# A change to a kernel

A Trainium2 kernel in Tile. Each change is traced through the code before it is run; then its result is given, and at the end why.

## The inputs

From the reference program:

~~~python
D_MODEL = 1024
BATCH = 1
SEQ = 512
DEPTH = 2
N_MIXERS = 2
S5_GROUP = 16
S5_GROUPS = D_MODEL // S5_GROUP
S5_STATE = 64
N_HEADS = 16
HEAD_DIM = D_MODEL // N_HEADS
IDX_HEADS = 8
IDX_DIM = 64
TOPK_MAX = 256
Q_BLOCK = 128
ROPE_THETA = 10000.0
D_FF = ((8 * D_MODEL // 3 + 255) // 256) * 256
N_S5 = (DEPTH + 1) // 2
N_DSA = DEPTH // 2
DSA_PROJ = 3 * D_MODEL + IDX_HEADS * IDX_DIM + IDX_DIM + IDX_HEADS
EPS = 1e-6
kernel_name = 'hybrid_s5_dsa_swiglu_trunk'
_drawn_inputs = setup_inputs
def setup_inputs(seed: int = 0) -> dict:
    key = jax.random.key(seed)
    ks = jax.random.split(key, 20)
    f32 = jnp.float32
    nrm = lambda k, shape, s: jax.random.normal(k, shape, f32) * s
    x = jax.random.normal(ks[0], (BATCH, SEQ, D_MODEL), f32)
    n_idx = jnp.arange(S5_STATE, dtype=f32)
    s5_lambda_re = -0.5 + nrm(ks[1], (N_S5, S5_GROUPS, S5_STATE), 0.01)
    s5_lambda_im = math.pi * n_idx[None, None, :] + nrm(ks[2], (N_S5, S5_GROUPS, S5_STATE), 0.01)
    s5_log_dt = jax.random.uniform(ks[3], (N_S5, S5_GROUPS), f32, math.log(1e-3), math.log(1e-1))
    s5_b_re = nrm(ks[4], (N_S5, S5_GROUPS, S5_STATE, S5_GROUP), (2 * S5_GROUP) ** -0.5)
    s5_b_im = nrm(ks[5], (N_S5, S5_GROUPS, S5_STATE, S5_GROUP), (2 * S5_GROUP) ** -0.5)
    s5_c_re = nrm(ks[6], (N_S5, S5_GROUPS, S5_GROUP, S5_STATE), (2 * S5_STATE) ** -0.5)
    s5_c_im = nrm(ks[7], (N_S5, S5_GROUPS, S5_GROUP, S5_STATE), (2 * S5_STATE) ** -0.5)
    s5_d = nrm(ks[8], (N_S5, D_MODEL), 1.0)
    s5_w_glu = nrm(ks[9], (N_S5, D_MODEL, 2 * D_MODEL), D_MODEL ** -0.5)
    dsa_w_in = nrm(ks[10], (N_DSA, D_MODEL, DSA_PROJ), D_MODEL ** -0.5)
    dsa_q_norm = 1.0 + nrm(ks[11], (N_DSA, HEAD_DIM), 0.02)
    dsa_k_norm = 1.0 + nrm(ks[12], (N_DSA, HEAD_DIM), 0.02)
    dsa_w_o = nrm(ks[13], (N_DSA, D_MODEL, D_MODEL), D_MODEL ** -0.5)
    ffn_w_gate_up = nrm(ks[14], (DEPTH, D_MODEL, 2 * D_FF), D_MODEL ** -0.5)
    ffn_w_down = nrm(ks[15], (DEPTH, D_FF, D_MODEL), D_FF ** -0.5)
    norm_mix = 1.0 + nrm(ks[16], (DEPTH, D_MODEL), 0.02)
    norm_ffn = 1.0 + nrm(ks[17], (DEPTH, D_MODEL), 0.02)
    return {'x': x, 's5_lambda_re': s5_lambda_re, 's5_lambda_im': s5_lambda_im, 's5_log_dt': s5_log_dt,
            's5_b_re': s5_b_re, 's5_b_im': s5_b_im, 's5_c_re': s5_c_re, 's5_c_im': s5_c_im,
            's5_d': s5_d, 's5_w_glu': s5_w_glu, 'dsa_w_in': dsa_w_in, 'dsa_q_norm': dsa_q_norm,
            'dsa_k_norm': dsa_k_norm, 'dsa_w_o': dsa_w_o, 'ffn_w_gate_up': ffn_w_gate_up,
            'ffn_w_down': ffn_w_down, 'norm_mix': norm_mix, 'norm_ffn': norm_ffn}
def setup_inputs(seed=0):
    import zlib
    import numpy as np
    out = dict(_drawn_inputs(seed))
    spreads = {}
    factors = {'s5_lambda_re': 8.0, 'dsa_q_norm': 8.0, 'dsa_k_norm': 8.0, 'norm_mix': 2.902}
    for name, (base, spread) in spreads.items():
        noise = np.random.default_rng([zlib.crc32(name.encode()), seed]).standard_normal(out[name].shape)
        drawn = base * np.exp(spread * noise) if base else spread * noise
        out[name] = jnp.asarray(drawn.astype(out[name].dtype))
    for name, factor in factors.items():
        out[name] = (out[name] * factor).astype(out[name].dtype)
    return out
~~~

## The kernel

This version passes the check below. Parts that the changes do not touch are left out, as marked.

~~~python
from contextlib import ExitStack
import numpy as np
import concourse.bass as bass
import concourse.tile as tile
from concourse import mybir
from concourse.masks import make_identity
from concourse._compat import with_exitstack
F32 = mybir.dt.float32
F32R = mybir.dt.float32r
BF16 = mybir.dt.bfloat16
I32 = mybir.dt.int32
AF = mybir.ActivationFunctionType
ALU = mybir.AluOpType
AX = mybir.AxisListType
PSUM = bass.MemoryType.PSUM
P = 128
D = 1024
S = 512
KT = D // P
FF = 2816
FT = FF // P
EPS = 1e-6
TB = S // P
G = 64
H16 = 16
SP = 64
GP = G // 2
T8 = 8
NCH = S // T8
UN = 8
UGP = GP // UN
GLU_BLOCKS = (0, 0, 4, 4, 2, 2, 2, 2)
ROUND = 12582912.0
# ... lines 34 to 36 left out
EXPC = (1.9875691500e-4, 1.3981999507e-3, 8.3334519073e-3, 4.1665795894e-2, 1.6666665459e-1, 5.0000001201e-1)
TWO_PI = 0.6366197723675814
PIO2 = (1.5703125, 4.837512969970703125e-4, 7.549789948768648e-8)
SINC = (-1.9515295891e-4, 8.3321608736e-3, -1.6666654611e-1)
COSC = (2.443315711809948e-5, -1.388731625493765e-3, 4.166664568298827e-2)
NH = 16
HD = 64
IH = 8
TOPK = 128
FILL = -1.0e30
GONE = -3.0e38
NEG = 2.0**100
NA = 15
NB = 4
def rope_consts():
    inv = (10000.0 ** (-np.arange(0, HD, 2) / HD)).astype(np.float32)
    ang = np.arange(S, dtype=np.float32)[:, None] * inv[None, :]
    cos = np.cos(ang).astype(np.float32)
    sin = np.sin(ang).astype(np.float32)
    return np.concatenate([cos, cos, -sin, sin], axis=1)
class Small:
    def __init__(self, eng, pool, shape, tag):
        self.eng, self.pool, self.shape, self.tag, self.n = eng, pool, list(shape), tag, 0
    def new(self, dt=F32):
        self.n += 1
        return self.pool.tile(self.shape, dt, name=f"{self.tag}{self.n}")
    def tt(self, a, b, op, out=None):
        out = self.new() if out is None else out
        self.eng.tensor_tensor(out, a, b, op=op)
        return out
    def mul(self, a, b, out=None):
        return self.tt(a, b, ALU.mult, out)
    def add(self, a, b, out=None):
        return self.tt(a, b, ALU.add, out)
    def sub(self, a, b, out=None):
        return self.tt(a, b, ALU.subtract, out)
    def ts(self, a, s1, s2, op0, op1=None, out=None):
        out = self.new() if out is None else out
        if op1 is None:
            self.eng.tensor_scalar(out, a, s1, None, op0=op0)
        else:
            self.eng.tensor_scalar(out, a, s1, s2, op0=op0, op1=op1)
        return out
    def stt(self, a, s, b, op0, op1, out=None):
        out = self.new() if out is None else out
        self.eng.scalar_tensor_tensor(out, a, s, b, op0=op0, op1=op1)
        return out
    def exp(self, x, out=None):
        x = self.ts(x, -87.0, 88.0, ALU.max, ALU.min)
        n = self.ts(x, LOG2E, ROUND, ALU.mult, ALU.add)
        self.ts(n, -ROUND, None, ALU.add, out=n)
        r = self.stt(n, -LN2_HI, x, ALU.mult, ALU.add, x)
        self.stt(n, -LN2_LO, r, ALU.mult, ALU.add, r)
        ni = self.new(I32)
        self.eng.tensor_scalar(ni, n, 8388608.0, 127.0 * 8388608.0, op0=ALU.mult, op1=ALU.add)
        q = self.ts(r, EXPC[0], None, ALU.mult, out=n)
        for cf in EXPC[1:] + (1.0,):
            self.stt(q, cf, r, ALU.add, ALU.mult, q)
        return self.stt(q, 1.0, ni.bitcast(F32), ALU.add, ALU.mult, out)
    def cos_sin(self, th):
# ... lines 97 to 114 left out
        self.ts(k, 1.0, None, ALU.add, out=k)
# ... lines 116 to 123 left out
        return self.sub(c, t, c), self.add(s2, t2, s2)
    def cmul(self, ar, ai, br, bi, outr, outi, tmp):
        t1, t2, t3, t4 = tmp
        self.mul(ar, br, t1)
        self.mul(ai, bi, t2)
        self.mul(ar, bi, t3)
        self.mul(ai, br, t4)
        return self.sub(t1, t2, outr), self.add(t3, t4, outi)
class Trunk:
    def __init__(self, tc, ctx):
        self.tc, self.nc = tc, tc.nc
        nc = tc.nc
        self.cp = ctx.enter_context(tc.tile_pool(name="const", bufs=1))
        self.xp = ctx.enter_context(tc.tile_pool(name="xp", bufs=1))
        self.hp = ctx.enter_context(tc.tile_pool(name="hp", bufs=1))
        self.wp = ctx.enter_context(tc.tile_pool(name="wp", bufs=3))
        self.ap = ctx.enter_context(tc.tile_pool(name="ap", bufs=1))
        self.tp = ctx.enter_context(tc.tile_pool(name="tp", bufs=2))
        self.pp = ctx.enter_context(tc.tile_pool(name="pp", bufs=4, space=PSUM))
        self.ident = self.cp.tile([P, P], F32, name="ident")
        make_identity(nc, self.ident)
        self.ones = self.cp.tile([P, P], F32, name="ones")
        nc.vector.memset(self.ones, 1.0)
        self.mean = self.cp.tile([P, 1], F32, name="mean")
        nc.vector.memset(self.mean, 1.0 / D)
        self.mhalf = self.cp.tile([P, 8], F32, name="mhalf")
# ... lines 150 to 152 left out
    def slot(self, tag, shape, name, dt=F32):
        return self.ap.tile(shape, dt, name=name, tag=tag)
    def scratch(self, k, shape, name, dt=F32):
        return self.xp.tile(shape, dt, name=name, tag=f"x{k}")
    def hslot(self, k, shape, name, dt=F32):
        return self.hp.tile(shape, dt, name=name, tag=f"h{k}")
    def tmp(self, tag, name=None):
        bufs = dict(A=2, B=2, ssq=1)[tag]
        return self.tp.tile([P, S], F32, name=name or tag, tag=tag, bufs=bufs)
    def acc(self, which=None):
        if which is None:
            self.turn = 1 - self.turn
            which = self.turn
        return self.pp.tile([P, S], F32, name=f"acc{which}", bufs=2)
    def tr(self):
        return self.pp.tile([P, S], F32, name="tr", bufs=2)
    def lg(self):
        return self.pp.tile([P, S], F32, name="lg", bufs=2)
    def wblock(self, src, nk, cols, lo_engine=None):
        nc = self.nc
        raw_t = self.wp.tile([P, KT * P], F32, name="w_raw", bufs=2)
        hi_t = self.wp.tile([P, KT * P], F32R, name="w_hi", bufs=3)
        lo_t = self.wp.tile([P, KT * P], F32R, name="w_lo", bufs=3)
# ... lines 176 to 184 left out
    def mm3(self, out, whi, wlo, xx, start, stop):
        mm = self.nc.tensor.matmul
        mm(out, lhsT=whi, rhs=xx[:, 0], start=start, stop=False)
        mm(out, lhsT=whi, rhs=xx[:, 1], start=False, stop=False)
        mm(out, lhsT=wlo, rhs=xx[:, 0], start=False, stop=stop)
    def norm_split(self, gain):
        nc = self.nc
        h = []
        ssq = self.tmp("ssq")
        for k in range(KT):
            hk = self.hslot(k, [P, 2, S], f"h{k}", F32R)
            nc.scalar.activation(hk[:, 0], self.x[k], AF.Copy, scale=gain[:, k : k + 1])
            nc.vector.scalar_tensor_tensor(
                hk[:, 1], self.x[k], gain[:, k : k + 1], hk[:, 0], op0=ALU.mult, op1=ALU.subtract)
            if k == 0:
                nc.scalar.activation(ssq, self.x[k], AF.Square)
            else:
                sq = self.tmp("A", "sq")
                nc.scalar.activation(sq, self.x[k], AF.Square)
                nc.vector.tensor_tensor(ssq, ssq, sq, op=ALU.add)
            h.append(hk)
        pr = self.tr()
        for t in range(TB):
            nc.tensor.matmul(pr[:, t : t + 1], lhsT=ssq[:, t * P : (t + 1) * P], rhs=self.mean, start=True, stop=True)
        ms = self.cp.tile([P, TB], F32, name="ms")
        nc.vector.tensor_scalar(ms, pr[:, :TB], EPS, None, op0=ALU.add)
        rt = self.cp.tile([P, TB], F32, name="rt")
        nc.gpsimd.tensor_tensor(rt, ms, self.mhalf[:, :TB], op=ALU.pow)
        return h, rt
    def rinv_bcast(self, rt):
        nc = self.nc
        diag = self.tmp("A", "diag")
        for t in range(TB):
            nc.vector.tensor_scalar(diag[:, t * P : (t + 1) * P], self.ident, rt[:, t : t + 1], None, op0=ALU.mult)
        pb = self.tr()
        nc.tensor.matmul(pb, lhsT=self.ones, rhs=diag, start=True, stop=True)
        rinv = self.tmp("ssq", "rinv")
        nc.vector.tensor_copy(rinv, pb)
        return rinv
    def ffn(self, gain, w_gu, w_dn):
# ... lines 225 to 235 left out
        for f in range(FT):
            ps = []
            for off in (0, FF):
# ... lines 239 to 242 left out
                ps.append(pt)
            g = self.tmp("A", "g")
            nc.vector.tensor_tensor(g, ps[0], rinv, op=ALU.mult)
            nc.scalar.activation(g, g, AF.Silu)
            u = self.tmp("B", "u")
            nc.vector.tensor_tensor(u, ps[1], rinv, op=ALU.mult)
            nc.vector.tensor_tensor(u, u, g, op=ALU.mult)
            if a[f][0] == "a":
                t = self.slot(f"a{f}", [P, 2, S], f"f{f}", F32R)
            else:
                _, i, j = a[f]
                if i not in big:
                    big[i] = self.slot(f"b{i}", [P, 2, 2, S], f"fb{i}", F32R)
                t = big[i][:, j]
            nc.scalar.activation(t[:, 0], u, AF.Copy)
            nc.vector.tensor_tensor(t[:, 1], u, t[:, 0], op=ALU.subtract)
            at.append(t)
        for d in range(KT):
# ... lines 261 to 269 left out
    def s5(self, gain_row, x_ap, lre, lim, ldt, b_re, b_im, c_re, c_im, d_ap, w_glu):
        nc = self.nc
        V, PL, AC, PE = nc.vector, nc.gpsimd, nc.scalar, nc.tensor
        ident = self.ident
        tc = self.tc
        wg = w_glu.rearrange("(k p) f -> p k f", p=P)
        st = ExitStack()
        sp = st.enter_context(tc.tile_pool(name="s5s", bufs=1, side="right"))
        U = [self.hslot(i, [P, 16, NCH], f"U{i}") for i in range(4)]
        def Ug(g):
            return U[g // 16][:, g % 16]
        hB = self.hslot(4, [P, 2, GP, H16], "hB")
        hC = self.hslot(5, [P, 2, GP, H16], "hC")
        Br, Bd, Bs = hB[:, 0], hB[:, 1], hC[:, 0]
        pst = [hC[:, 1].rearrange("p g h -> p (g h)").rearrange("p (k g) -> p k g", k=T8),
               self.tmp("ssq", "psti").rearrange("p (k g) -> p k g", k=T8)]
        Cst = self.hslot(6, [P, G, H16], "Cst")
        Csw = sp.tile([P, G, H16], F32, name="Csw")
        Dd = self.hslot(7, [P, D], "Dd")
        pwr = sp.tile([P, 9, GP], F32, name="pwr")
        pwi = sp.tile([P, 9, GP], F32, name="pwi")
        qr = sp.tile([P, T8, GP], F32, name="qr")
        qi = sp.tile([P, T8, GP], F32, name="qi")
        qs = sp.tile([P, T8, GP], F32, name="qs")
        ephr = sp.tile([P, 6, GP], F32, name="ephr")
        ephi = sp.tile([P, 6, 2, GP], F32, name="ephi")
        r8 = sp.tile([P, GP], F32, name="r8")
        lam = sp.tile([GP, 2, P], F32, name="lam")
        nc.sync.dma_start(out=lam[:, 0], in_=lre.rearrange("(gp g2) p -> gp (g2 p)", g2=2))
        nc.sync.dma_start(out=lam[:, 1], in_=lim.rearrange("(gp g2) p -> gp (g2 p)", g2=2))
        ldt2 = sp.tile([GP, 2], F32, name="ldt2")
        nc.sync.dma_start(out=ldt2, in_=ldt.rearrange("(gp g2) -> gp g2", g2=2))
        bst = []
        for i, a in enumerate((b_re, b_im)):
            t = self.slot(f"b{i}", [GP, P, H16], f"braw{i}")
            nc.sync.dma_start(out=t, in_=a.rearrange("(gp g2) p h -> gp (g2 p) h", g2=2))
            bst.append(t)
        xc = []
        xv = x_ap.rearrange("(c j) d -> c j d", j=T8)
        for j in range(T8):
            t = self.slot(f"a{j}", [NCH, D], f"xc{j}")
            nc.sync.dma_start(out=t, in_=xv[:, j])
            xc.append(t)
        gb = self.slot("a12", [P, GP, 2, H16], "gb")
        nc.sync.dma_start(out=gb.rearrange("p a b c -> p (a b c)"),
                          in_=gain_row.rearrange("(o d) -> o d", o=1).to_broadcast([P, D]))
        craw = self.slot("b2", [P, 8, 3, SP], "craw")
        for i, a in ((0, c_re), (1, c_im), (2, c_re)):
            nc.sync.dma_start(out=craw[:, :, i], in_=a.rearrange("g h p -> (g h) p").rearrange("(q r) p -> r q p", q=8))
        nc.sync.dma_start(out=Dd, in_=d_ap.rearrange("(o d) -> o d", o=1).to_broadcast([P, D]))
        sgn = sp.tile([P, 1], F32, name="sgn")
        V.memset(sgn[:SP], 1.0)
        V.memset(sgn[SP:], -1.0)
        ldb = sp.tile([GP, 2, SP], F32, name="ldb")
        V.tensor_copy(ldb, ldt2.unsqueeze(2).to_broadcast([GP, 2, SP]))
        pp = self.tr()
        PE.transpose(pp[:, 0:GP], lam[:, 0], ident[:GP, :GP])
        PE.transpose(pp[:, GP : 2 * GP], lam[:, 1], ident[:GP, :GP])
        PE.transpose(pp[:, 2 * GP : 3 * GP], ldb.rearrange("p a b -> p (a b)"), ident[:GP, :GP])
        prm = sp.tile([P, 3, GP], F32, name="prm")
        V.tensor_copy(prm.rearrange("p a b -> p (a b)"), pp[:, : 3 * GP])
        sm = Small(V, sp, [P, GP], "sm")
        cm = [sm.new() for _ in range(4)]
        lr, li = prm[:, 0], prm[:, 1]
        dt = sm.exp(prm[:, 2])
        er = sm.exp(sm.mul(lr, dt))
        co, si = sm.cos_sin(sm.mul(li, dt))
        V.memset(pwr[:, 0], 1.0)
        V.memset(pwi[:, 0], 0.0)
        ar = sm.mul(er, co, pwr[:, 1])
        ai = sm.mul(er, si, pwi[:, 1])
        den = sm.mul(lr, lr, cm[0])
        d2 = sm.mul(li, li, cm[1])
        a1 = sm.ts(ar, -1.0, None, ALU.add)
        rd = sm.add(den, d2, cm[2])
        V.reciprocal(rd, rd)
        fr = sm.mul(a1, lr)
        t1 = sm.mul(ai, li, cm[0])
        fi = sm.mul(ai, lr)
        t2 = sm.mul(a1, li, cm[1])
        sm.add(fr, t1, fr)
        sm.sub(fi, t2, fi)
        sm.mul(fr, rd, fr)
        sm.mul(fi, rd, fi)
        pwt = self.scratch(3, [P, 4, 4, GP], "pwt")
        for k0, n in ((1, 1), (2, 2), (4, 4)):
            sc = Small(V, sp, [P, n, GP], f"pw{n}_")
            tmp = [pwt[:, i, :n] for i in range(4)]
            mr = pwr[:, k0].unsqueeze(1).to_broadcast([P, n, GP])
            mi = pwi[:, k0].unsqueeze(1).to_broadcast([P, n, GP])
            sc.cmul(pwr[:, 1 : 1 + n], pwi[:, 1 : 1 + n], mr, mi,
                    pwr[:, k0 + 1 : k0 + 1 + n], pwi[:, k0 + 1 : k0 + 1 + n], tmp)
        sc = Small(V, sp, [P, T8, GP], "qf")
        qt = self.scratch(4, [P, 2, T8, GP], "qt")
        q3 = self.scratch(3, [P, 2, T8, GP], "q3")
        sc.cmul(pwr[:, 0:T8], pwi[:, 0:T8], fr.unsqueeze(1).to_broadcast([P, T8, GP]),
                fi.unsqueeze(1).to_broadcast([P, T8, GP]), qr, qi, [qt[:, 0], qt[:, 1], qs, q3[:, 0]])
        V.tensor_tensor(qs, qr, qi, op=ALU.add)
        bi = self.scratch(2, [P, GP, H16], "bi")
        for i, t in ((0, Br), (1, bi)):
            pb = self.tr()
            for h in range(H16):
                PE.transpose(pb[:, h * GP : (h + 1) * GP], bst[i][:, :, h], ident[:GP, :GP])
            for g2 in range(2):
                hs = slice(g2 * SP, (g2 + 1) * SP)
                V.tensor_tensor(t[hs], pb[hs].rearrange("p (h g) -> p g h", h=H16), gb[hs, :, g2], op=ALU.mult)
        V.tensor_tensor(Bs, Br, bi, op=ALU.add)
        V.tensor_tensor(Bd, bi, Br, op=ALU.subtract)
        e = er
        for i in range(3):
            e = sm.mul(e, e, r8 if i == 2 else e)
        sg = Small(PL, sp, [P, GP], "sg")
        cg = [sg.new() for _ in range(4)]
        for i in range(3):
            co, si = sg.cmul(co, si, co, si, ephr[:, 0] if i == 2 else co, ephi[:, 0, 1] if i == 2 else si, cg)
        for i in range(1, 6):
            sg.cmul(ephr[:, i - 1], ephi[:, i - 1, 1], ephr[:, i - 1], ephi[:, i - 1, 1], ephr[:, i], ephi[:, i, 1], cg)
        PL.tensor_scalar(ephi[:, :, 0], ephi[:, :, 1], -1.0, None, op0=ALU.mult)
        for q in range(0, 8, 4):
            for i, t in ((0, Cst), (1, Csw)):
                pc = self.tr()
                for k in range(4):
                    PE.transpose(pc[:, k * P : (k + 1) * P], craw[:, q + k, i : i + 2].rearrange("p a b -> p (a b)"), ident)
                AC.activation(t[:, q * 8 : (q + 4) * 8].rearrange("p g h -> p (g h)"), pc, AF.Copy, scale=sgn)
        for i in range(2):
            for g2 in range(2):
                src = slice(g2 * SP, (g2 + 1) * SP)
                dst = slice(i * SP, (i + 1) * SP)
                AC.activation(pst[0][dst, :, g2::2], pwr[src, 1 : 1 + T8], AF.Copy)
                AC.activation(pst[1][dst, :, g2::2], pwi[src, 1 : 1 + T8], AF.Copy, scale=(-1.0, 1.0)[i])
        V.tensor_tensor(Dd, Dd, gb.rearrange("p a b c -> p (a b c)"), op=ALU.mult)
        dv = Dd.rearrange("p (g h) -> p g h", h=H16)
        PL.affine_select(out=dv, in_=dv, compare_op=ALU.is_equal, fill=0.0, base=-(P - H16),
                         pattern=[[0, G], [-1, H16]], channel_multiplier=1)
        ss = sp.tile([NCH, T8], F32, name="ss")
        for j in range(T8):
            junk = self.slot("a14", [NCH, D], "junk")
            AC.activation(junk, xc[j], AF.Square, accum_out=ss[:, j : j + 1])
        V.tensor_scalar(ss, ss, 1.0 / D, EPS, op0=ALU.mult, op1=ALU.add)
        rj = sp.tile([NCH, T8], F32, name="rj")
        PL.tensor_tensor(rj, ss, self.mhalf[:NCH, :T8], op=ALU.pow)
        def tokens(q):
            xn = self.slot(("b0", "b1")[q % 2], [NCH, 8, T8, H16], "xn")
            for j in range(T8):
                i_ = xc[j][:, q * P : (q + 1) * P].rearrange("p (g h) -> p g h", h=H16)
                if j % 4:
                    AC.activation(xn[:, :, j], i_, AF.Copy, scale=rj[:, j : j + 1])
                else:
                    V.tensor_scalar(xn[:, :, j], i_, rj[:, j : j + 1], None, op0=ALU.mult)
            pu = self.tr()
            for g in range(8):
                PE.transpose(pu[:, g * NCH : (g + 1) * NCH], xn[:, g].rearrange("p j h -> p (j h)"), ident[:NCH, :NCH])
            AC.activation(U[q // 2][:, (q % 2) * 8 : (q % 2 + 1) * 8].rearrange("p g c -> p (g c)"), pu, AF.Copy)
        NG = UGP * 2 * H16
        MM = []
        CZ = []
        for i in range(2):
            m = self.slot(f"a{10 + i}", [P, T8, NG], f"M{i}")
            PL.memset(m, 0.0)
            MM.append(m)
            cz = sp.tile([P, 2, UGP, 2, H16], F32, name=f"Cz{i}")
            PL.memset(cz, 0.0)
            CZ.append(cz)
        RT = self.scratch(7, [P, 2, UGP, NCH], "RT")
        PL.memset(RT, 0.0)
        y = []
        sh4 = [P, UGP, T8, H16]
        def unit_tables(u):
            gs = slice(u * UGP, (u + 1) * UGP)
            def pw(t):
                return t[:, ::-1, gs].rearrange("p k g -> p g k").unsqueeze(3).to_broadcast(sh4)
            def tb(t):
                return t[:, gs].unsqueeze(2).to_broadcast(sh4)
            W = self.slot(f"a{8 + u % 2}", [P, 2, UGP, T8, H16], "W")
            k1 = self.scratch(0, sh4, "k1")
            k2 = self.scratch(1, sh4, "k2")
            V.tensor_tensor(k1, tb(Br), pw(qs), op=ALU.mult)
            V.tensor_tensor(k2, tb(Bs), pw(qi), op=ALU.mult)
            V.tensor_tensor(W[:, 0], k1, k2, op=ALU.subtract)
            V.tensor_tensor(k2, tb(Bd), pw(qr), op=ALU.mult)
            V.tensor_tensor(W[:, 1], k1, k2, op=ALU.add)
            WT = self.slot("a12", [P, 2, UGP, P], "WT")
            for i in range(2):
                pt = self.tr()
                for j in range(UGP):
                    PE.transpose(pt[:, j * P : (j + 1) * P], W[:, i, j].rearrange("p s h -> p (s h)"), ident)
                AC.activation(WT[:, i].rearrange("p a b -> p (a b)"), pt, AF.Copy)
            cz = CZ[u % 2]
            for i in range(2):
                for g2 in range(2):
                    AC.activation(cz[g2 * SP : (g2 + 1) * SP, i, :, g2],
                                  Cst[i * SP : (i + 1) * SP, u * 8 + g2 : u * 8 + 8 : 2], AF.Copy)
            pk = self.tr()
            for j in range(UGP):
                o = pk[:, j * 2 * H16 : (j + 1) * 2 * H16]
                for i in range(2):
                    PE.matmul(o, lhsT=W[:, i, j].rearrange("p s h -> p (s h)"),
                              rhs=cz[:, i, j].rearrange("p a b -> p (a b)"), start=i == 0, stop=i == 1)
            Kd = sp.tile([P, NG], F32, name="Kd", bufs=2)
            V.tensor_tensor(Kd, pk[:, :NG], Dd[:, u * NG : (u + 1) * NG], op=ALU.add)
            M = MM[u % 2]
            for i in range(T8):
                nc.sync.dma_start(out=M[0 : (i + 1) * H16, i], in_=Kd[(T8 - 1 - i) * H16 : P])
            E = self.tp.tile([P, 2, UGP, NCH], F32, name="E", tag="A")
            ES = self.tp.tile([P, 2, UGP, NCH], F32, name="ES", tag="B")
            PL.memset(E[:, 0, :, 0:1], 1.0)
            PL.memset(E[:, 1, :, 0:1], 0.0)
            for i in range(6):
                n = 1 << i
                sh = [P, 2, UGP, n]
                e1t = sp.tile([P, 2, UGP, NCH // 2], F32, name="e1")
                e2t = sp.tile([P, 2, UGP, NCH // 2], F32, name="e2")
                e1, e2 = e1t[:, :, :, :n], e2t[:, :, :, :n]
                mr = ephr[:, i, gs].unsqueeze(1).unsqueeze(3).to_broadcast(sh)
                mi = ephi[:, i, :, gs].unsqueeze(3).to_broadcast(sh)
                PL.tensor_tensor(e1, E[:, :, :, :n], mr, op=ALU.mult)
                PL.tensor_tensor(e2, E[:, ::-1, :, :n], mi, op=ALU.mult)
                PL.tensor_tensor(E[:, :, :, n : 2 * n], e1, e2, op=ALU.add)
            AC.activation(ES[:, 0], E[:, 1], AF.Copy)
            AC.activation(ES[:, 1], E[:, 1], AF.Copy, scale=-1.0)
            AC.activation(RT[:, u % 2, :, 1:], r8[:, gs].unsqueeze(2).to_broadcast([P, UGP, NCH - 1]), AF.Copy)
            return WT, M, E, ES
        def unit_scan(u, WT, M, E, ES):
            ps = self.lg()
            S4 = ps.rearrange("p (i g c) -> p i g c", i=2, g=UGP)
            for i in range(2):
                for j in range(UGP):
                    for g2 in range(2):
                        hs = slice(g2 * SP, (g2 + 1) * SP)
                        PE.matmul(S4[hs, i, j], lhsT=WT[:, i, j, hs], rhs=Ug((u * UGP + j) * 2 + g2),
                                  start=True, stop=True)
            sh = [P, 2, UGP, NCH]
            z1 = self.scratch(2, sh, "z1")
            z2 = self.scratch(3, sh, "z2")
            z = self.scratch(4, sh, "z")
            Eb = E[:, 0:1].to_broadcast(sh)
            V.tensor_tensor(z1, S4, Eb, op=ALU.mult)
            V.tensor_tensor(z2, S4[:, ::-1], ES, op=ALU.mult)
# ... lines 508 to 512 left out
            X = self.scratch(5 + u % 2, [P, UGP, 2, NCH], "X")
            PL.memset(X[:, :, :, 0:1], 0.0)
            z1 = self.scratch(2, sh, "z1")
            z2 = self.scratch(3, sh, "z2")
            V.tensor_tensor(z1, z, Eb, op=ALU.mult)
            V.tensor_tensor(z2, z[:, ::-1], ES[:, ::-1], op=ALU.mult)
            for i in range(2):
                for g2 in range(2):
                    hs = slice(g2 * SP, (g2 + 1) * SP)
                    V.tensor_tensor(X[i * SP : (i + 1) * SP, :, g2, 1:], z1[hs, i, :, : NCH - 1],
                                    z2[hs, i, :, : NCH - 1], op=ALU.add)
            return X
        def unit_out(u, X, M):
            VV = self.slot("a13", [P, 8, T8, H16], "VV")
            Mv = M.rearrange("p i (g h) -> p i g h", h=H16)
            yg = self.slot("a14", [NCH, T8, 8, H16], "yg")
            for b in range(2):
                g0 = u * 8 + b * 4
                v = VV[:, b * 4 : b * 4 + 4]
                def tb(t):
                    return t[:, g0 : g0 + 4].unsqueeze(2).to_broadcast(sh4)
                def pw(t):
                    return t[:, :, g0 : g0 + 4].rearrange("p k g -> p g k").unsqueeze(3).to_broadcast(sh4)
                k2 = self.scratch(1, sh4, "k2")
                V.tensor_tensor(v, tb(Cst), pw(pst[0]), op=ALU.mult)
                V.tensor_tensor(k2, tb(Csw), pw(pst[1]), op=ALU.mult)
                V.tensor_tensor(v, v, k2, op=ALU.add)
                py = self.acc()
                for j in range(4):
                    o = py[:NCH, j * P : (j + 1) * P]
                    PE.matmul(o, lhsT=Ug(g0 + j), rhs=Mv[:, :, b * 4 + j], start=True, stop=False)
                    PE.matmul(o, lhsT=X[:, b * 2 + j // 2, j % 2], rhs=v[:, j].rearrange("p i h -> p (i h)"),
                              start=False, stop=True)
                AC.activation(yg[:, :, b * 4 : b * 4 + 4].rearrange("p i g h -> p g i h"),
                              py[:NCH].rearrange("p (g i h) -> p g i h", g=4, i=T8), AF.Gelu_apprx_tanh)
            pt = self.tr()
            for i in range(T8):
                PE.transpose(pt[:, i * NCH : (i + 1) * NCH], yg[:, i].rearrange("p g h -> p (g h)"), ident[:NCH, :NCH])
            yk = self.slot(f"a{u}", [P, 2, S], f"y{u}", F32R)
            pv = pt.rearrange("p (i c) -> p i c", c=NCH)
            hi = yk[:, 0].rearrange("p (c i) -> p i c", i=T8)
            lo = yk[:, 1].rearrange("p (c i) -> p i c", i=T8)
            AC.activation(hi, pv, AF.Copy)
            V.tensor_tensor(lo, pv, hi, op=ALU.subtract)
            y.append(yk)
        part, cut = {}, {}
        def glu_sum(d, i, k0, k1):
            whi, wlo = self.wblock(wg[:, k0:k1, i * D + d * P : i * D + (d + 1) * P], k1 - k0, P)
            pt = self.acc()
            for k in range(k0, k1):
                self.mm3(pt, whi[:, k - k0], wlo[:, k - k0], y[k], k == k0, k == k1 - 1)
            return pt
        def glu_part(d, i, k):
            if d // 2 not in part:
                part[d // 2] = self.slot(f"b{d // 2}", [P, 2, 2, S], "part")
            AC.activation(part[d // 2][:, d % 2, i], glu_sum(d, i, 0, k), AF.Copy)
            cut[d, i] = k
        todo = [(d, i) for d in reversed(range(KT)) for i in range(2)]
        tokens(0)
        tab = unit_tables(0)
        for u in range(UN):
            nxt = unit_tables(u + 1) if u + 1 < UN else None
            if u == 0:
                tokens(1)
            X = unit_scan(u, *tab)
            if u == 0:
                for q in range(2, UN):
                    tokens(q)
            for _ in range(GLU_BLOCKS[u]):
                glu_part(*todo.pop(0), u)
            unit_out(u, X, tab[1])
# ... lines 584 to 586 left out
        for t in range(TB):
            r = self.slot(f"a{8 + t}", [P, D], f"xr{t}")
            nc.sync.dma_start(out=r, in_=xt[:, t])
            xr.append(r)
        self.x = []
        for k in range(KT):
            xk = self.xp.tile([P, S], F32, name=f"xk{k}", tag=f"x{k}")
            px = self.tr()
            for t in range(TB):
                PE.transpose(px[:, t * P : (t + 1) * P], xr[t][:, k * P : (k + 1) * P], ident)
            AC.activation(xk, px, AF.Copy)
            self.x.append(xk)
        for d in range(KT):
            ps = []
            for i in (1, 0):
                ps.append(glu_sum(d, i, cut[d, i], KT))
            sg = self.tmp("A", "sg")
            vl = self.tmp("B", "vl")
            V.tensor_tensor(sg, ps[0], part[d // 2][:, d % 2, 1], op=ALU.add)
            AC.activation(sg, sg, AF.Sigmoid)
            V.tensor_tensor(vl, ps[1], part[d // 2][:, d % 2, 0], op=ALU.add)
            V.tensor_tensor(vl, vl, sg, op=ALU.mult)
            V.tensor_tensor(self.x[d], self.x[d], vl, op=ALU.add)
        st.close()
    def rope(self, out, src, tab, t, nh, a, b):
        nc = self.nc
        H = HD // 2
        cosb = tab[:, t, 0:HD].unsqueeze(1).to_broadcast([P, nh, HD])
        nc.vector.tensor_tensor(a, src, cosb, op=ALU.mult)
        for lo, hi in ((0, H), (H, 0)):
            nc.vector.tensor_tensor(
                b[:, :, lo : lo + H], src[:, :, hi : hi + H],
                tab[:, t, HD + lo : HD + lo + H].unsqueeze(1).to_broadcast([P, nh, H]), op=ALU.mult)
        nc.vector.tensor_tensor(out, a, b, op=ALU.add)
    def dsa(self, gain, w_in, qg, kg, w_o, rope_ap):
        nc, tc = self.nc, self.tc
        V, PL, AC, PE = nc.vector, nc.gpsimd, nc.scalar, nc.tensor
# ... lines 624 to 626 left out
        sp = st.enter_context(tc.tile_pool(name="dsas", bufs=1, side="right", reuse_waits="tile"))
        h, rt = self.norm_split(gain)
        rtab = self.slot("b3", [P, 3, TB, 2 * HD], "rtab")
        nc.sync.dma_start(out=rtab[:, 0], in_=rope_ap.rearrange("(t p) c -> p t c", p=P))
        H = HD // 2
        for i, g in ((1, qg), (2, kg)):
            gbt = sp.tile([P, HD], F32, name=f"rope_g{i}")
            nc.sync.dma_start(out=gbt, in_=g.rearrange("(o d) -> o d", o=1).to_broadcast([P, HD]))
            for dst, src in ((slice(0, HD), slice(0, HD)), (slice(HD, HD + H), slice(H, HD)),
                             (slice(HD + H, 2 * HD), slice(0, H))):
                n = dst.stop - dst.start
                V.tensor_tensor(rtab[:, i, :, dst], rtab[:, 0, :, dst],
                                gbt[:, src].unsqueeze(1).to_broadcast([P, TB, n]), op=ALU.mult)
        itab, qtab, ktab = rtab[:, 0], rtab[:, 1], rtab[:, 2]
        masks = [sp.tile([P, (b + 1) * P], F32, name=f"mask{b}") for b in range(TB)]
        V.memset(masks[0], 0.0)
        PL.affine_select(out=masks[0], in_=masks[0], compare_op=ALU.is_ge, fill=-NEG, base=0,
                         pattern=[[-1, P]], channel_multiplier=1)
        r2 = sp.tile([P, TB], F32, name="r2")
        V.tensor_tensor(r2, rt, rt, op=ALU.mult)
        wsc = sp.tile([P, TB], F32, name="wsc")
        V.tensor_scalar(wsc, r2, float(IH**-0.5 * HD**-0.5), None, op0=ALU.mult)
        V.tensor_scalar(r2, r2, 1.0 / HD, None, op0=ALU.mult)
        wi = sp.tile([P, TB, IH], F32, name="wi")
        nsq = sp.tile([P, TB, NH], F32, name="nsq")
        vv = [self.slot(t, [P, D], "v" + t) for t in ("a13", "a14")]
        vb = self.slot("b2", [P, 2, D], "vb2")
        vv += [vb[:, 0], vb[:, 1]]
        qi = [[big[:, 2 * e : 2 * e + 2] for e in range(2)]
              for big in (self.slot(f"b{i}", [P, 4, S], f"qi{i}", F32R) for i in range(2))]
        ki = self.slot("a12", [P, 2, S], "ki", F32R)
        def weights(c0, n):
            nk = min(KT, KT * P // n)
            out = []
            for k0 in range(0, KT, nk):
                m = min(nk, KT - k0)
                whi, wlo = self.wblock(win[:, k0 : k0 + m, c0 : c0 + n], m, n, PL)
                out += [(whi[:, j], wlo[:, j]) for j in range(m)]
            return out
        def project(w, t, n):
            pt = self.acc(0)
            ts = slice(t * P, (t + 1) * P)
            for k, (whi, wlo) in enumerate(w):
                for i, (l, ww) in enumerate(((0, whi), (1, whi), (0, wlo))):
                    PE.matmul(pt[:, :n], lhsT=h[k][:, l, ts], rhs=ww, start=(k == 0 and i == 0),
                              stop=(k == KT - 1 and i == 2))
            return pt
        def head_norm(src, nh, t, out, scale):
            sqv = self.tmp("B", "hn_sq")[:, : nh * HD].rearrange("p (h d) -> p h d", d=HD)
            AC.activation(sqv, src, AF.Square)
            ms = sp.tile([P, 4], F32, name="hn_ms", bufs=2)
            V.reduce_sum(ms[:, :nh], sqv, axis=AX.X)
            V.tensor_scalar(ms[:, :nh], ms[:, :nh], r2[:, t : t + 1], EPS, op0=ALU.mult, op1=ALU.add)
            pw = sp.tile([P, 4], F32, name="hn_pw", bufs=2)
            PL.tensor_tensor(pw[:, :nh], ms[:, :nh], self.mhalf[:, :nh], op=ALU.pow)
            V.tensor_scalar(out, pw[:, :nh], rt[:, t : t + 1], scale, op0=ALU.mult, op1=ALU.mult)
        def hv(ap, nh):
            return ap[:, : nh * HD].rearrange("p (h d) -> p h d", d=HD)
        def rope(src, tab, t, nh):
            ab = self.tmp("A", "rope_ab")
            ro = self.tmp("A", "rope_o")
            self.rope(hv(ro, nh), src, tab, t, nh, hv(ab, nh), hv(ab[:, S // 2 :], nh))
            return ro
        def put_T(ro, t):
            pt = self.tr()
            for i in range(2):
                PE.transpose(pt[:, i * P : (i + 1) * P], ro[:, i * P : (i + 1) * P], self.ident)
            v = pt[:, : 2 * P].rearrange("p (i c) -> p i c", i=2)
            return v[:HD], v[HD:]
        def put_q(dst, ro, t):
            ts = slice(t * P, (t + 1) * P)
            for e, v in enumerate(put_T(ro, t)):
                AC.activation(dst[e][:HD, :, ts], v, AF.Copy)
                V.tensor_tensor(dst[e][HD:, :, ts], v, dst[e][:HD, :, ts], op=ALU.subtract)
        def put_k(dst, low, ro, t):
            ts = slice(t * P, (t + 1) * P)
            for e, v in enumerate(put_T(ro, t)):
                AC.activation(dst[e][:HD, :, ts], v, AF.Copy)
                V.tensor_tensor(low[e][:HD, :, ts], v, dst[e][:HD, :, ts], op=ALU.subtract)
                AC.activation(dst[e][HD:, :, ts], v, AF.Copy)
        def index_heads():
# ... lines 708 to 714 left out
            for t in range(TB):
# ... lines 716 to 719 left out
                kf = sp.tile([P, 1], F32, name="kf", bufs=2)
# ... lines 721 to 729 left out
        def score():
            for b in range(1, TB):
                L = (b + 1) * P
                sc = masks[b]
                for i in range(IH):
# ... lines 735 to 738 left out
                    rl = sp.tile([P, S], F32, name="pe", bufs=3)
# ... lines 740 to 748 left out
        def select():
            for b in range(1, TB):
                sc = masks[b]
                for r in range(TOPK // 8):
                    m8 = sp.tile([P, 8], F32, name="m8", bufs=4)
                    V.max(m8, sc)
                    V.match_replace(out=sc, in_to_replace=m8, in_values=sc, imm_value=GONE)
                    if r == TOPK // 8 - 1:
                        V.tensor_scalar(sc, sc, GONE / 2, -NEG, op0=ALU.is_gt, op1=ALU.mult)
                    yield
        def values(s):
            w = weights(2 * D + s * 4 * HD, 4 * HD)
            for t in range(TB):
                pt = project(w, t, 4 * HD)
                AC.activation(vv[t][:, s * 4 * HD : (s + 1) * 4 * HD], pt[:, : 4 * HD], AF.Copy, scale=rt[:, t : t + 1])
                yield
        qk = {}
        def queries_keys(s):
# ... lines 767 to 770 left out
            for t in range(TB):
                pk = project(w, t, 4 * HD)
                fk = sp.tile([P, 4], F32, name="fk", bufs=2)
# ... lines 774 to 785 left out
        def make_o(i):
            if i in (0, 2, 5):
                self.ob = self.slot({0: "b0", 2: "b1", 5: "b3"}[i], [P, 2, 2, S], f"o{i}", F32R)
            oo.append(self.slot({4: "a12", 7: "a0"}[i], [P, 2, S], f"o{i}", F32R) if i in (4, 7)
                      else self.ob[:, {0: 0, 1: 1, 2: 0, 3: 1, 5: 0, 6: 1}[i]])
            return oo[-1]
        def attend(s):
            q, k, kl = qk[s]
            po = [self.acc(1) for _ in range(2)]
            rs = sp.tile([P, 2, TB, 2], F32, name="rs", bufs=2)
            for b in range(TB):
                L = (b + 1) * P
                for i in range(4):
# ... lines 799 to 804 left out
                    pe = sp.tile([P, S], F32, name="pe", bufs=3)
                    nm = sp.tile([P, 1], F32, name="nm", bufs=4)
                    V.tensor_tensor_reduce(out=pe[:, :L], in0=pl[:, :L], in1=masks[b], scale=nsq[:, b, hh : hh + 1],
                                           scalar=-GONE, op0=ALU.add, op1=ALU.min, accum_out=nm)
                    sm = sp.tile([P, 1], F32, name="sm", bufs=4)
# ... lines 810 to 814 left out
                    pT = sp.tile([P, S], F32, name="pT", bufs=2)
# ... lines 816 to 831 left out
        def out_proj(half):
            for d in range(KT):
                whi, wlo = self.wblock(wo[:, half * 4 : half * 4 + 4, d * P : (d + 1) * P], 4, P)
                pt = self.acc(0)
                for j in range(4):
                    self.mm3(pt, whi[:, j], wlo[:, j], oo[half * 4 + j], j == 0, j == 3)
                V.tensor_tensor(self.x[d], pt, self.x[d], op=ALU.add)
                yield
        def mix(a, b, na, nb):
            live = True
            while live:
                live = False
                for g, n in ((a, na), (b, nb)):
                    for _ in range(n):
                        live = next(g, self) is not self or live
# ... lines 847 to 851 left out
        for _ in out_proj(1):
            pass
        st.close()
    def store(self, out):
        nc = self.nc
        ov = out.rearrange("(t p) d -> p t d", p=P)
        for k in range(KT):
            pt = self.tr()
            for t in range(TB):
                nc.tensor.transpose(pt[:, t * P : (t + 1) * P], self.x[k][:, t * P : (t + 1) * P], self.ident)
            o = self.tmp("A", "o")
            nc.scalar.activation(o, pt, AF.Copy)
            nc.sync.dma_start(out=ov[:, :, k * P : (k + 1) * P], in_=o.rearrange("p (t c) -> p t c", c=P))
# ... lines 865 to 868 left out
):
# ... lines 870 to 872 left out
    grow = m.cp.tile([3 * KT, P], F32, name="grow")
    for i, a in enumerate((norm_ffn[0], norm_mix[1], norm_ffn[1])):
        nc.sync.dma_start(out=grow[i * KT : (i + 1) * KT], in_=a.rearrange("(k p) -> k p", p=P))
    gains = m.cp.tile([P, 3 * KT], F32, name="gains")
# ... lines 877 to 883 left out
_INS = [
# ... lines 885 to 888 left out
_OUTS = [((1, 512, 1024), "float32")]
def kernel(**inputs):
# ... lines 891 to 899 left out
    for name, a in named.items():
        arrays[f"in_{name}_dram"] = a
        args.append(nc.dram_tensor(f"in_{name}_dram", a.shape, _mybir.dt.from_np(a.dtype), kind="ExternalInput").ap())
    for i, (shape, dtype) in enumerate(_OUTS):
        dt = _mybir.dt.from_np(_np.dtype(dtype))
        args.append(nc.dram_tensor(f"out_{i}_dram", shape, dt, kind="ExternalOutput").ap())
# ... lines 906 to 910 left out
~~~

## The check

Each version is built for the chip and then run in the instruction-level simulator with its race detector on. The run must end, and the outputs must be finite and agree with the reference within bounds. A version can fail by a data race, a semaphore race, a deadlock, NaN or inf, wrong values, a read of memory that it has not written, or a refusal by the build. The simulator fills memory that was never written with NaN and refuses most reads of bytes that still belong to an earlier tile. Tile gives a tile its slot at its first write; tiles of one tag take their slots in the order in which the code first writes them, while other ready work may be reordered; a deadlock over slots is found when the kernel is built.

## Change 1, to the kernel above

~~~diff
--- before.py
+++ after.py
@@ -286,10 +286,9 @@
         Cst = self.hslot(6, [P, G, H16], "Cst")
         Csw = sp.tile([P, G, H16], F32, name="Csw")
         Dd = self.hslot(7, [P, D], "Dd")
-        pwr = sp.tile([P, 9, GP], F32, name="pwr")
-        pwi = sp.tile([P, 9, GP], F32, name="pwi")
-        qr = sp.tile([P, T8, GP], F32, name="qr")
-        qi = sp.tile([P, T8, GP], F32, name="qi")
+        pqr = sp.tile([P, 9, 2, GP], F32, name="pqr")
+        pqi = sp.tile([P, 9, 2, GP], F32, name="pqi")
+        pwr, pwi, qr, qi = pqr[:, :, 0], pqi[:, :, 0], pqr[:, :T8, 1], pqi[:, :T8, 1]
         qs = sp.tile([P, T8, GP], F32, name="qs")
         ephr = sp.tile([P, 6, GP], F32, name="ephr")
         ephi = sp.tile([P, 6, 2, GP], F32, name="ephi")
@@ -304,15 +303,15 @@
             t = self.slot(f"b{i}", [GP, P, H16], f"braw{i}")
             nc.sync.dma_start(out=t, in_=a.rearrange("(gp g2) p h -> gp (g2 p) h", g2=2))
             bst.append(t)
+        gb = self.slot("a12", [P, GP, 2, H16], "gb")
+        nc.sync.dma_start(out=gb.rearrange("p a b c -> p (a b c)"),
+                          in_=gain_row.rearrange("(o d) -> o d", o=1).to_broadcast([P, D]))
         xc = []
         xv = x_ap.rearrange("(c j) d -> c j d", j=T8)
         for j in range(T8):
             t = self.slot(f"a{j}", [NCH, D], f"xc{j}")
             nc.sync.dma_start(out=t, in_=xv[:, j])
             xc.append(t)
-        gb = self.slot("a12", [P, GP, 2, H16], "gb")
-        nc.sync.dma_start(out=gb.rearrange("p a b c -> p (a b c)"),
-                          in_=gain_row.rearrange("(o d) -> o d", o=1).to_broadcast([P, D]))
         craw = self.slot("b2", [P, 8, 3, SP], "craw")
         for i, a in ((0, c_re), (1, c_im), (2, c_re)):
             nc.sync.dma_start(out=craw[:, :, i], in_=a.rearrange("g h p -> (g h) p").rearrange("(q r) p -> r q p", q=8))
@@ -328,6 +327,16 @@
         PE.transpose(pp[:, 2 * GP : 3 * GP], ldb.rearrange("p a b -> p (a b)"), ident[:GP, :GP])
         prm = sp.tile([P, 3, GP], F32, name="prm")
         V.tensor_copy(prm.rearrange("p a b -> p (a b)"), pp[:, : 3 * GP])
+        bi = self.scratch(2, [P, GP, H16], "bi")
+        for i, t in ((0, Br), (1, bi)):
+            pb = self.tr()
+            for h in range(H16):
+                PE.transpose(pb[:, h * GP : (h + 1) * GP], bst[i][:, :, h], ident[:GP, :GP])
+            for g2 in range(2):
+                hs = slice(g2 * SP, (g2 + 1) * SP)
+                V.tensor_tensor(t[hs], pb[hs].rearrange("p (h g) -> p g h", h=H16), gb[hs, :, g2], op=ALU.mult)
+        V.tensor_tensor(Bs, Br, bi, op=ALU.add)
+        V.tensor_tensor(Bd, bi, Br, op=ALU.subtract)
         sm = Small(V, sp, [P, GP], "sm")
         cm = [sm.new() for _ in range(4)]
         lr, li = prm[:, 0], prm[:, 1]
@@ -343,61 +352,39 @@
         a1 = sm.ts(ar, -1.0, None, ALU.add)
         rd = sm.add(den, d2, cm[2])
         V.reciprocal(rd, rd)
-        fr = sm.mul(a1, lr)
+        fr = sm.mul(a1, lr, qr[:, 0])
         t1 = sm.mul(ai, li, cm[0])
-        fi = sm.mul(ai, lr)
+        fi = sm.mul(ai, lr, qi[:, 0])
         t2 = sm.mul(a1, li, cm[1])
         sm.add(fr, t1, fr)
         sm.sub(fi, t2, fi)
         sm.mul(fr, rd, fr)
         sm.mul(fi, rd, fi)
-        pwt = self.scratch(3, [P, 4, 4, GP], "pwt")
-        for k0, n in ((1, 1), (2, 2), (4, 4)):
-            sc = Small(V, sp, [P, n, GP], f"pw{n}_")
-            tmp = [pwt[:, i, :n] for i in range(4)]
-            mr = pwr[:, k0].unsqueeze(1).to_broadcast([P, n, GP])
-            mi = pwi[:, k0].unsqueeze(1).to_broadcast([P, n, GP])
-            sc.cmul(pwr[:, 1 : 1 + n], pwi[:, 1 : 1 + n], mr, mi,
-                    pwr[:, k0 + 1 : k0 + 1 + n], pwi[:, k0 + 1 : k0 + 1 + n], tmp)
-        sc = Small(V, sp, [P, T8, GP], "qf")
-        qt = self.scratch(4, [P, 2, T8, GP], "qt")
-        q3 = self.scratch(3, [P, 2, T8, GP], "q3")
-        sc.cmul(pwr[:, 0:T8], pwi[:, 0:T8], fr.unsqueeze(1).to_broadcast([P, T8, GP]),
-                fi.unsqueeze(1).to_broadcast([P, T8, GP]), qr, qi, [qt[:, 0], qt[:, 1], qs, q3[:, 0]])
+        sm.cmul(fr, fi, ar, ai, qr[:, 1], qi[:, 1], cm)
+        sm.cmul(ar, ai, ar, ai, pwr[:, 2], pwi[:, 2], cm)
+        for k0 in (2, 4):
+            pt_ = [self.scratch(3 + i, [P, 2, k0, 2, GP], f"pt{i}") for i in range(2)]
+            sh = [P, k0, 2, GP]
+            mr, mi = (t[:, k0].unsqueeze(1).unsqueeze(2).to_broadcast(sh) for t in (pwr, pwi))
+            Small(V, sp, sh, "").cmul(pqr[:, 0:k0], pqi[:, 0:k0], mr, mi, pqr[:, k0 : 2 * k0], pqi[:, k0 : 2 * k0],
+                                      [pt_[i // 2][:, i % 2] for i in range(4)])
+        sm.cmul(pwr[:, 4], pwi[:, 4], pwr[:, 4], pwi[:, 4], pwr[:, 8], pwi[:, 8], cm)
         V.tensor_tensor(qs, qr, qi, op=ALU.add)
-        bi = self.scratch(2, [P, GP, H16], "bi")
-        for i, t in ((0, Br), (1, bi)):
-            pb = self.tr()
-            for h in range(H16):
-                PE.transpose(pb[:, h * GP : (h + 1) * GP], bst[i][:, :, h], ident[:GP, :GP])
-            for g2 in range(2):
-                hs = slice(g2 * SP, (g2 + 1) * SP)
-                V.tensor_tensor(t[hs], pb[hs].rearrange("p (h g) -> p g h", h=H16), gb[hs, :, g2], op=ALU.mult)
-        V.tensor_tensor(Bs, Br, bi, op=ALU.add)
-        V.tensor_tensor(Bd, bi, Br, op=ALU.subtract)
         e = er
         for i in range(3):
             e = sm.mul(e, e, r8 if i == 2 else e)
-        sg = Small(PL, sp, [P, GP], "sg")
-        cg = [sg.new() for _ in range(4)]
-        for i in range(3):
-            co, si = sg.cmul(co, si, co, si, ephr[:, 0] if i == 2 else co, ephi[:, 0, 1] if i == 2 else si, cg)
+        def twice(c, s_, co_, so):
+            sm.mul(s_, s_, cm[0])
+            sm.stt(s_, 2.0, c, ALU.mult, ALU.mult, so)
+            sm.ts(cm[0], -2.0, 1.0, ALU.mult, ALU.add, co_)
+        ca, sa = sm.new(), sm.new()
+        twice(co, si, ca, sa)
+        twice(ca, sa, co, si)
+        twice(co, si, ephr[:, 0], ephi[:, 0, 1])
         for i in range(1, 6):
-            sg.cmul(ephr[:, i - 1], ephi[:, i - 1, 1], ephr[:, i - 1], ephi[:, i - 1, 1], ephr[:, i], ephi[:, i, 1], cg)
-        PL.tensor_scalar(ephi[:, :, 0], ephi[:, :, 1], -1.0, None, op0=ALU.mult)
-        for q in range(0, 8, 4):
-            for i, t in ((0, Cst), (1, Csw)):
-                pc = self.tr()
-                for k in range(4):
-                    PE.transpose(pc[:, k * P : (k + 1) * P], craw[:, q + k, i : i + 2].rearrange("p a b -> p (a b)"), ident)
-                AC.activation(t[:, q * 8 : (q + 4) * 8].rearrange("p g h -> p (g h)"), pc, AF.Copy, scale=sgn)
-        for i in range(2):
-            for g2 in range(2):
-                src = slice(g2 * SP, (g2 + 1) * SP)
-                dst = slice(i * SP, (i + 1) * SP)
-                AC.activation(pst[0][dst, :, g2::2], pwr[src, 1 : 1 + T8], AF.Copy)
-                AC.activation(pst[1][dst, :, g2::2], pwi[src, 1 : 1 + T8], AF.Copy, scale=(-1.0, 1.0)[i])
-        V.tensor_tensor(Dd, Dd, gb.rearrange("p a b c -> p (a b c)"), op=ALU.mult)
+            twice(ephr[:, i - 1], ephi[:, i - 1, 1], ephr[:, i], ephi[:, i, 1])
+        V.tensor_scalar(ephi[:, :, 0], ephi[:, :, 1], -1.0, None, op0=ALU.mult)
+        PL.tensor_tensor(Dd, Dd, gb.rearrange("p a b c -> p (a b c)"), op=ALU.mult)
         dv = Dd.rearrange("p (g h) -> p g h", h=H16)
         PL.affine_select(out=dv, in_=dv, compare_op=ALU.is_equal, fill=0.0, base=-(P - H16),
                          pattern=[[0, G], [-1, H16]], channel_multiplier=1)
@@ -420,6 +407,19 @@
             for g in range(8):
                 PE.transpose(pu[:, g * NCH : (g + 1) * NCH], xn[:, g].rearrange("p j h -> p (j h)"), ident[:NCH, :NCH])
             AC.activation(U[q // 2][:, (q % 2) * 8 : (q % 2 + 1) * 8].rearrange("p g c -> p (g c)"), pu, AF.Copy)
+        tokens(0)
+        for q in range(0, 8, 4):
+            for i, t in ((0, Cst), (1, Csw)):
+                pc = self.tr()
+                for k in range(4):
+                    PE.transpose(pc[:, k * P : (k + 1) * P], craw[:, q + k, i : i + 2].rearrange("p a b -> p (a b)"), ident)
+                AC.activation(t[:, q * 8 : (q + 4) * 8].rearrange("p g h -> p (g h)"), pc, AF.Copy, scale=sgn)
+        for i in range(2):
+            for g2 in range(2):
+                src = slice(g2 * SP, (g2 + 1) * SP)
+                dst = slice(i * SP, (i + 1) * SP)
+                AC.activation(pst[0][dst, :, g2::2], pwr[src, 1 : 1 + T8], AF.Copy)
+                AC.activation(pst[1][dst, :, g2::2], pwi[src, 1 : 1 + T8], AF.Copy, scale=(-1.0, 1.0)[i])
         NG = UGP * 2 * H16
         MM = []
         CZ = []
@@ -568,7 +568,6 @@
             AC.activation(part[d // 2][:, d % 2, i], glu_sum(d, i, 0, k), AF.Copy)
             cut[d, i] = k
         todo = [(d, i) for d in reversed(range(KT)) for i in range(2)]
-        tokens(0)
         tab = unit_tables(0)
         for u in range(UN):
             nxt = unit_tables(u + 1) if u + 1 < UN else None
~~~

### Trace

1. Hunks in the diff's order.
 - `pwr`, `pwi`, `qr`, `qi` become views of two `sp` tiles, `pqr` and `pqi`, each [P, 9, 2, GP]. Plane 0 holds powers and plane 1 holds the q values.
 - The `gb` load (tag a12) moves ahead of the `xc` loads (a0 to a7).
 - The `bi`/`Br` transposes (tag `tr`, x2) and `Bs`, `Bd` move ahead of the `sm` arithmetic.
 - `fr` and `fi` are written into `qr[:, 0]` and `qi[:, 0]`. The power ladder of k0 = 1, 2, 4 plus a q product becomes a joint ladder for k0 in (2, 4), with scratch tags x3 and x4.
 - The phase doubling moves from GpSimd to VectorE, through `twice`. The `Dd` product moves to GpSimd.
 - The Cst/Csw transposes and the `pst` copies move behind a `tokens(0)` that is now called before `MM`. The later `tokens(0)` is removed.

2. Shapes of the new views. `pwr = pqr[:, :, 0]` is [P, 9, GP] with indices 0 to 8, and `qr = pqr[:, :T8, 1]` is [P, 8, GP] with indices 0 to 7. The readers `pw(qs)`, `pw(qr)` and `pw(qi)` take 8 reversed indices, and the `pst` copies take `pwr[src, 1 : 1 + T8]`, which is 1 to 8. Every index lies inside the view. The needed writes are therefore power indices 0 to 8 and q indices 0 to 7; `pqr[:, 8, 1]` is never read.

3. Does the early B block read anything before it exists? It reads `bst[i]` (loaded above it), `ident`, and `gb`, whose DMA is now issued earlier still. `Br`, `Bs` and `Bd` are views of `hB` and `hC`. x2 takes `bi`, and the next x2 tile is `z1` in `unit_scan`, written after. Tile derives the waits from these accesses. This closes at `V.tensor_tensor(Bd, bi, Br, op=ALU.subtract)`, the last reader of `bi`.

4. Start of the ladder. `V.memset(pwr[:, 0], 1.0)` and `V.memset(pwi[:, 0], 0.0)` fill power 0. `ar` and `ai` are `pwr[:, 1]` and `pwi[:, 1]`. `fr = sm.mul(a1, lr, qr[:, 0])` and its followers fill q index 0. Is `cm` free when it becomes the four temporaries? `t1` is cm[0], `t2` is cm[1], and `rd` is cm[2]; the last read of `rd` is `sm.mul(fi, rd, fi)`, ahead of the first `sm.cmul`. It is free. Then `sm.cmul(fr, fi, ar, ai, qr[:, 1], qi[:, 1], cm)` fills q index 1, and `sm.cmul(ar, ai, ar, ai, pwr[:, 2], pwi[:, 2], cm)` fills power 2. Written so far: powers 0, 1, 2; q 0, 1.

5. Loop trip k0 = 2. `mr`, `mi` are `pwr[:, 2]`, `pwi[:, 2]`, broadcast from [P, 1, 1, GP] to [P, 2, 2, GP]. Inputs are `pqr[:, 0:2]` and `pqi[:, 0:2]`, all written. Outputs are `pqr[:, 2:4]` and `pqi[:, 2:4]`. The output covers index 2 of plane 0, the same bytes as `mr`: does that spoil a product? `cmul` makes t1 to t4 first and only then issues `self.sub(t1, t2, outr), self.add(t3, t4, outi)`, so all reads of `mr` and `mi` precede the writes. Index 2 becomes 1·p² − 0·p², which is p² again. Temporaries are two tiles [P, 2, 2, 2, GP], indexed by `i // 2` and `i % 2`, four distinct pieces. After this trip powers 0 to 3 and q 0 to 3 are written.

6. Loop trip k0 = 4, the last. `t[:, k0]` is now `pwr[:, 4]` and `pwi[:, 4]`. Who writes index 4 before this trip? Listing every earlier write of plane 0: the memsets write 0, `ar` and `ai` write 1, the squaring writes 2, and trip k0 = 2 writes 2 and 3, since `k0 : 2 * k0` is 2:4 with an exclusive end. None writes 4. The previous version's ladder wrote `k0 + 1 : k0 + 1 + n`, so its k0 = 2 trip with n = 2 produced 3 and 4; the new ladder's range starts one lower and loses index 4 at that point. The only new writer of index 4 is this same trip, through `pqr[:, 4:8]`, after its four multiplications have read it.

7. Is there any other source for those bytes? The line after the loop, `sm.cmul(pwr[:, 4], pwi[:, 4], pwr[:, 4], pwi[:, 4], pwr[:, 8], pwi[:, 8], cm)`, only reads index 4. `cos_sin` has lines left out, but it is handed `th` and returns new tiles; the printed call `sm.cos_sin(sm.mul(li, dt))` gives it no view of `pqr`. So `self.mul(ar, br, t1)` with `br = mr` reads bytes of `pqr` that nothing has written under that tile, on all 128 partitions and all 32 columns of index 4, and `pwi` likewise. No schedule changes this: even program order has no write to wait for.

8. What follows from it. The four temporaries take the fill value, and `pqr[:, 4:8]`, `pqi[:, 4:8]` and index 8 inherit it. From there it would pass to `qs`, `W`, `pst` and the outputs. The read itself comes first, at the first multiplication of trip k0 = 4.

9. Remaining places, briefly. `twice` makes s² into cm[0], then 2·s·c, then 1 − 2·s²; the sequence (co, si), (ca, sa), (co, si), ephr[:, 0] never writes an operand that it still needs. The argument order matches `stt(a, s, b, op0, op1, out)` and `ts(a, s1, s2, op0, op1, out)`. `ephi[:, :, 0]` is negated after all six entries exist.

10. `PL.tensor_tensor(Dd, ...)` has only SBUF operands. The Trainium skill's PSUM page bars GpSimd from PSUM, which this product does not touch. The following `affine_select` on the same engine reads `Dd`, and Tile tracks that dependency.

11. Early `tokens(0)`: `xn` takes tag b0 after `braw0`, whose readers, the B transposes, are now earlier in the code, so the slot can be released. It reads `xc` and `rj`, both written above it. Cst, Csw and `pst` are still written before `unit_tables(0)`, which reads Cst. No slot cycle shows here.

12. Weighing. One fault is certain on every schedule: trip k0 = 4 reads `pwr[:, 4]` and `pwi[:, 4]` before anything writes them. NaN on the way would be its consequence, ranked second as a label for the same fault. The forecast is a read of never-written memory.

Verdict before the run: it reads memory that it has not written, or goes out of bounds (chance of passing: 3 in 100).

### Result

The version read memory that it had not written, or went out of bounds.

~~~text
RuntimeError: Attempt to read data for sbuf tensor pqr_100 (id: 20) accessed memory that's uninitialized
~~~

## Trying a fix

Step 6 already found this: `pqr_100` (id 20) is the tile `pqr`, whose power 4 the first product of trip k0 = 4 reads unwritten; `pqi` shares the gap. Squaring power k0 // 2 into power k0 before each trip supplies both powers and keeps the joint ladder.

~~~diff
--- before.py
+++ after.py
@@ -362,6 +362,7 @@
         sm.mul(fi, rd, fi)
         sm.cmul(fr, fi, ar, ai, qr[:, 1], qi[:, 1], cm)
-        sm.cmul(ar, ai, ar, ai, pwr[:, 2], pwi[:, 2], cm)
         for k0 in (2, 4):
+            hr, hi_ = pwr[:, k0 // 2], pwi[:, k0 // 2]
+            sm.cmul(hr, hi_, hr, hi_, pwr[:, k0], pwi[:, k0], cm)
             pt_ = [self.scratch(3 + i, [P, 2, k0, 2, GP], f"pt{i}") for i in range(2)]
             sh = [P, k0, 2, GP]
~~~

Power 2 comes from power 1 and power 4 from power 2, each before its broadcast is read. Trips then fill indices 2 to 3 and 4 to 7 of both planes, and the closing square fills power 8. The patch adds no tile, and `cm` is free. The remaining risk is what the early stop hid: the order of the early `tokens(0)`, or rounding in `twice`. Neither shows a fault in the printed code. Chance of passing: 88 in 100.

The patched version passed the check.

The run confirms that with power 4 squared before trip k0 = 4 the check passes; the patched version was not run on a chip. The patch cures the fault and gives up no part of the change: the joint ladder, the doubling through `twice` and the early `tokens(0)` all stay. The pass covers these together; no run tested one of them alone. The printed code shows no other place to mend.

## Why change 1 failed

The deciding rule, from the check's own statement that it fails a read of memory not written: every byte that a VectorE product reads needs an earlier write under its tile. Before the change the ladder's trip k0 = 2 wrote `k0 + 1 : k0 + 1 + n`, powers 3 and 4, so each trip found its factor. On a chip, not run, the code gives those bytes no defined value, so powers and q from index 4 up would be wrong.

The trace in hindsight. Step 6 decided it, and its list of writers holds when recounted. Steps 5 and 8 fit too: the in-place index 2 is safe, and index 8 inherits the fault. Step 7 leaned on `cos_sin`, whose lines are partly left out; the printed call passes it no view of `pqr`, and the message bears out the conclusion. The NaN of step 12 is a consequence of the same fault, and the patched version lacks its source. The pass settles, for the simulator, the points of steps 9 to 11 about `twice`, `Dd` on GpSimd and the earlier `tokens(0)`.

To carry over. When the index ranges of a ladder are changed, list the indices written before each trip and check that every index the trip reads, its factor's included, is among them.
